# A change to a kernel

A Trainium2 kernel in raw Bass. Each change is traced through the code before it is run; then its result is given, and at the end why.

## The inputs

From the reference program:

~~~python
D_MODEL = 1024
BATCH = 1
SEQ = 512
DEPTH = 1
N_META = 16
BLOCK = 128
PAD = BLOCK - N_META
WINDOW = 128
A_HEADS = 8
A_KV_HEADS = 2
A_HEAD_DIM = 64
B_HEADS = 8
B_HEAD_DIM = 64
B_Q_RANK = 256
B_KV_RANK = 128
IDX_HEADS = 4
IDX_DIM = 64
TOPK_MAX = 256
N_BUCKETS = 32
MAX_DISTANCE = 128
TOTAL_HEADS = A_HEADS + B_HEADS
D_FF = -(-8 * D_MODEL // (3 * 256)) * 256
EPS = 1e-6
NEG = -1e30
IN_WIDTHS = (A_HEADS * A_HEAD_DIM, A_KV_HEADS * A_HEAD_DIM, A_KV_HEADS * A_HEAD_DIM,
             B_Q_RANK, B_KV_RANK, IDX_HEADS * IDX_DIM, IDX_DIM, IDX_HEADS, 2 * D_MODEL)
IN_SPLITS = tuple(sum(IN_WIDTHS[:i + 1]) for i in range(len(IN_WIDTHS) - 1))
D_IN = sum(IN_WIDTHS)
HEAD_DIM = 64
A_HEADS_2 = D_MODEL // 256
A_V_DIM = 2 * HEAD_DIM
A_WIDTH = A_HEADS_2 * A_V_DIM
B_HEADS_2 = D_MODEL // 128
B_KV_HEADS = max(1, B_HEADS_2 // 4)
B_GROUP = B_HEADS_2 // B_KV_HEADS
B_WIDTH = B_HEADS_2 * HEAD_DIM
D_FF_2 = -(-8 * D_MODEL // (3 * 256)) * 256
VA_W = A_WIDTH
def setup_inputs(seed=0):
    out = dict(first_inputs(seed))
    for name, value in second_inputs(seed + 1).items():
        if name != "x":
            out[name + "_2"] = value
    return out
def setup_inputs(seed=0):
    import zlib
    import numpy as np
    out = dict(_drawn_inputs(seed))
    spreads = {}
    factors = {'b_gates': 8.0,
     'q_norm_g': 8.0,
     'kv_norm_g': 4.826,
     'idx_k_ln_g': 3.27,
     'idx_k_ln_b': 5.704,
     'sinks': 8.0,
     'norm_mix_2': 3.536,
     'lambda_q1_2': 8.0,
     'lambda_k1_2': 3.091,
     'subln_gain_2': 6.679,
     'sink_logits_2': 64.0,
     'norm_ffn_2': 4.061,
     'norm_final_2': 8.052,
     'lambda_q2_2': 8.0,
     'lambda_k2_2': 8.0}
    for name, (base, spread) in spreads.items():
        noise = np.random.default_rng([zlib.crc32(name.encode()), seed]).standard_normal(out[name].shape)
        drawn = base * np.exp(spread * noise) if base else spread * noise
        out[name] = jnp.asarray(drawn.astype(out[name].dtype))
    for name, factor in factors.items():
        out[name] = (out[name] * factor).astype(out[name].dtype)
    return out
~~~

## The kernel

This version passes the check below. Parts that the changes do not touch are left out, as marked.

~~~python
from contextlib import ExitStack
import numpy as np
import concourse.bass as bass
from concourse import mybir
F32 = mybir.dt.float32
F32R = mybir.dt.float32r
BF16 = mybir.dt.bfloat16
I32 = mybir.dt.int32
ACT = mybir.ActivationFunctionType
ALU = mybir.AluOpType
AX_X = mybir.AxisListType.X
P = 128
D = 1024
KD = D // P
SEQ = 512
# ... lines 16 to 21 left out
FPARTS = (8, 6, 8)
assert sum(FPARTS) * P == FF
NFH = max(FPARTS)
HD = 64
NH = 8
EPS = 1e-6
NEG = -1e30
TAKEN = -3e38
MASK = 1e30
TOPK = 128
BUCKETS = 32
QSCALE = HD ** -0.5
LAMBDA0 = 0.8 - 0.6
RSQRT_SEED = float(0x5F3759DF)
TOKEN_SUMS = (0, 1, 3, 2)
NEAR = 2 * P
LEN_A = NEAR + P - 1
LEN_B = NKEY + P - 1
WIN2 = 3 * P
DIST = 7 * P
HN_ROW = 576
GATES1_COL = 1476
def bucket(dist):
    exact = BUCKETS // 2
    d = np.maximum(dist, 1).astype(np.float32)
    span = np.float32(np.log(128 / exact))
    large = exact + (np.log(d / np.float32(exact)) / span * np.float32(BUCKETS - exact)).astype(np.int32)
    return np.where(dist < exact, dist, np.minimum(large, BUCKETS - 1))
def bucket_rows():
    out = []
    for length, far in ((LEN_A, P), (LEN_B, 1 << 20)):
        dist = (length - P) - np.arange(length)
        dead = (dist < 0) | (dist >= far)
        hot = np.zeros((BUCKETS + 1, length), np.float32)
        live = np.flatnonzero(~dead)
        hot[bucket(dist[live]), live] = 1.0
        hot[BUCKETS, dead] = 1.0
        out.append(hot)
# ... lines 60 to 66 stand in the diff
    return (l - 1) * sum(counts) + sum(counts[:part])
def gate_pairs(l, part):
    first = gate_pairs_before(l, part)
    return [(p, first + (p - GATE_PLAIN[part]) // 2) for p in range(GATE_PLAIN[part], FPARTS[part], 2)]
def pair_list(l, part):
    return [e for i, n in gate_pairs(l, part) for e in ((i, 2 * n, False), (i + 1, 2 * n + 1, True))]
def before_part(l, part):
    return (l - 1) * sum(FPARTS) + sum(FPARTS[:part])
FPAIRS = FF // P // 2
def first_pair(part):
    return sum(FPARTS[:part]) // 2
def tile_col(part, i):
    return (first_pair(part) + i // 2 + FPAIRS * (i % 2)) * P
def hid_slot(part, i):
    return i // 2 + FPARTS[part] // 2 * (i % 2)
def summed_pairs(part):
    return first_pair(part) + GATE_PLAIN[part] // 2, first_pair(part) + FPARTS[part] // 2
def down_before(l, part):
    return KD * (3 * l - 3 + part)
SUM_DMAS = 16
SUMS_AT = {1: (0, 2, 3, 4, 5, 6, 8, 12, 14), 2: (0, 4, 8, 12, 12, 14, 16, 20, 24)}
PHASES = [("kv1", 4, KD, 1), ("bq1", 2, KD, 1), ("iq1", 2, KD, 1), ("aq1", 4, KD, 2), ("uq1", 4, 2, 1),
          ("gates1", 2 * KD, KD, 1), ("br1", 2 * KD, 4, 1), ("out1", KD, KD, 1),
          *feed_forward(1),
          ("kv2", 10, KD, 1), ("qa2", 4, KD, 1), ("qb2", 4, KD, 2),
          ("gates2", 2 * KD, KD, 1), ("br2", 2 * KD, 4, 1), ("out2", KD, KD, 1),
          *feed_forward(2)]
KC = {n: kc for n, _, kc, _ in PHASES}
PAIRS = {n: s // 2 for n, s, _, _ in PHASES}
LOADS = {n: d for n, _, _, d in PHASES}
PAIR0, LOAD0, AFTER = {}, {}, {}
_pairs = _loads = 0
for _i, (_n, _s, _kc, _d) in enumerate(PHASES):
    PAIR0[_n], LOAD0[_n] = _pairs, _loads
    AFTER[_n] = PHASES[_i + 1][0] if _i + 1 < len(PHASES) else None
    _pairs += _s // 2
    _loads += _s // 2 * _d
POOL_LOW = ("iq1", "aq1", "uq1", "gates1", "qa2", "qb2", "gates2")
# ... lines 105 to 148 left out
def window2_units():
    for i in range(NB):
        lo, hi = max(i - 1, 0), min(i + 1, NB - 1)
        n = hi - lo + 1
        w, m, bias = (0, n * P, META + P) if i == 0 else (0, n * P, META) if i == 2 else (META, 0, 0)
        for h in PAIRED:
            yield i, h, lo, n * P, w, m, bias, [(lo + c, w + P * c) for c in range(n)]
# ... lines 156 to 183 left out
def build(nc, t, out):
    with ExitStack() as ctx:
# ... lines 186 to 326 left out
        ft, o = at("ft", [P, 5, SEQ], o)
# ... lines 328 to 375 left out
        lo = [sem(f"lo{b}") for b in range(2)]
        mm = [sem(f"mm{b}") for b in range(2)]
# ... lines 378 to 392 left out
        lg_mm, lg_taken, lg_used = [sem(n) for n in "lg_mm lg_taken lg_used".split()]
        sel_ok, top_ok = sem("sel_ok"), sem("top_ok")
        th_ok = [sem(f"th_ok{b}") for b in range(2)]
        ph = {}
        for n, unused in (("w1", "meta"), ("la", "es"), ("df", ""), ("w2", "")):
            ph[n] = {k: sem(f"{n}_{k}") for k in "s neg p pt ptx pv meta es on".split() if k != unused}
        oT_mm, o_hi, o_lo = [sem(n) for n in "oT_mm o_hi o_lo".split()]
        mix_ok, mix_hi, mix_lo, t_ok, hid_ok, hid_hi, hid_lo = [
            sem(n) for n in "mix_ok mix_hi mix_lo t_ok hid_ok hid_hi hid_lo".split()]
        h_sq, h_sq2, hg_hi, hg_lo = [sem(n) for n in "h_sq h_sq2 hg_hi hg_lo".split()]
        biasD_ok, biasW_ok, dist_ok, df_sum, y_sq = [
            sem(n) for n in "biasD_ok biasW_ok dist_ok df_sum y_sq".split()]
        recip_ok, kbm_ok = sem("recip_ok"), sem("kbm_ok")
        gate_rest_in, rest_hi = sem("gate_rest_in"), sem("rest_hi")
        hg_ok, xt_sum, xt_hi, xt_lo = [sem(n) for n in "hg_ok xt_sum xt_hi xt_lo".split()]
        sums_in, ws_hi, ws_lo = [sem(n) for n in "sums_in ws_hi ws_lo".split()]
        ws_in = [sem(f"ws_in{half}") for half in range(2)]
        acc_x, acc_y, out_x, out_y, out_z, gate_ok = [sem(n) for n in "acc_x acc_y out_x out_y out_z gate_ok".split()]
        upper_ok = sem("upper_ok")
        fin_gain, fin_rms, fin_out = sem("fin_gain"), sem("fin_rms"), sem("fin_out")
        last_mm, last_add, last_sq, last_sum_ok = sem("last_mm"), sem("last_add"), sem("last_sq"), sem("last_sum_ok")
        fin_t, fin_ok = [sem("fin_t0"), sem("fin_t1")], [sem("fin_ok0"), sem("fin_ok1")]
        block = ctx.enter_context(nc.Block())
        def by_rows(w, k0=0, kc=None):
            v = w.rearrange("(k p) n -> p k n", p=P)
            return v if kc is None else v[:, k0:k0 + kc, :]
        win1, win2 = by_rows(t["w_in"][0]), by_rows(t["w_in_2"][0])
        @block.sync
        def _(sp):
            def load(name, i, b, src, col, piece=0, width=P):
                kc = KC[name]
                slot = stage[:, b, 0:kc * P].rearrange("p (k n) -> p k n", k=kc)
                if piece == 0 and not (name == "kv1" and isinstance(i, int) and i == 0):
                    sp.wait_ge(lo[b], PAIR0[name] + i)
                sp.dma_start(slot[:, :, piece:piece + width], src[:, :, bass.ds(col, width)]).then_inc(w_in[b], 16)
            def load_pair(name, i, q, l, m, pair):
                w = by_rows(w_ffn[l, m])
                load(name, i, 0, w, pair * P)
                if q:
                    sp.wait_ge(ws_lo, 2 * q - 1)
                sp.dma_start(wsum[:, 0:2 * SEQ].rearrange("p (k n) -> p k n", n=P), by_rows(w_sums[l, m, 0])[:, :, pair * P:(pair + 1) * P]).then_inc(ws_in[0], 16)
                sp.wait_ge(lo[1], PAIR0[name] + i)
                sp.dma_start(stage[:, 1, SEQ:2 * SEQ].rearrange("p (k n) -> p k n", n=P),
                             w[:, KD // 2:, (FPAIRS + pair) * P:(FPAIRS + pair + 1) * P]).then_inc(w_in[1], 16)
                if q:
                    sp.wait_ge(ws_lo, 2 * q)
                sp.dma_start(wsum[:, 2 * SEQ:].rearrange("p (k n) -> p k n", n=P), by_rows(w_sums[l, m, 1])[:, :, pair * P:(pair + 1) * P]).then_inc(ws_in[1], 16)
            def load_down(name, i, b, wd, part):
                n = FPARTS[part] // 2
                sp.wait_ge(lo[b], PAIR0[name] + i)
                for half in range(2):
                    rows_ = by_rows(wd, first_pair(part) + FPAIRS * half, n)
                    sp.dma_start(stage[:, b, half * n * P:(half + 1) * n * P].rearrange("p (k n) -> p k n", k=n),
                                 rows_[:, :, bass.ds(i * (2 * P) + b * P, P)]).then_inc(w_in[b], 16)
            kv_cols = (1024, 1408, 512, 640)
            XQ = D // 4
            for q in range(4):
                sp.dma_start(xin[:, :, q * XQ:(q + 1) * XQ], t["x"][0].rearrange("(n p) d -> p n d", p=P)[:, :, q * XQ:(q + 1) * XQ]).then_inc(x_in[q], 16)
                if q == 1:
                    load("kv1", 0, 0, win1, kv_cols[0])
            for name, n in ROWS[1:]:
                src = t[name].rearrange("a (k p) -> (a k) p", p=P) if len(t[name].shape) == 2 else t[name].rearrange("(k p) -> k p", p=P)
                sp.dma_start(rows[ROW[name]:ROW[name] + n, :], src).then_inc(rows_in, 16)
            load("kv1", 0, 1, win1, kv_cols[1])
            sp.dma_start(tab[0:BUCKETS, :], t["rel_bias"]).then_inc(tab_in, 16)
            sp.dma_start(hotA[:], t["hot_a"]).then_inc(tab_in, 16)
            sp.dma_start(hotB[:], t["hot_b"]).then_inc(tab_in, 16)
            for n in range(2, 4):
                load("kv1", 1, n % 2, win1, kv_cols[n])
            sp.dma_start(wuk[:], t["w_uk"][0].rearrange("c h d -> c (h d)")).then_inc(wuk_in, 16)
            sp.dma_start(wuv[:], t["w_uv"][0].rearrange("c h d -> c (h d)")).then_inc(wuk_in, 16)
            for n in range(2):
                load("bq1", 0, n, win1, 768 + n * P)
            for n in range(2):
                load("iq1", 0, n, win1, 1152 + n * P)
            for n in range(4):
                for half in range(2):
                    load("aq1", n // 2, n % 2, win1, (n + 4 * half) * HD, half * HD, HD)
            for n in range(4):
                load("uq1", n // 2, n % 2, by_rows(t["w_uq"][0]), n * P)
                if n == 1:
                    sp.dma_start(stage[:, 0, 2 * P:KD * P].rearrange("p (k n) -> p k n", n=P), win1[:, 2:KD, GATES1_COL:GATES1_COL + P]).then_inc(gate_rest_in, 16)
            def layer_rest(l, win, gates_at, wa, wb, wo, wg, wu, wd):
                if l == 1:
                    sp.wait_ge(lo[0], PAIR0["gates1"])
                    sp.dma_start(stage[:, 0, 0:2 * P].rearrange("p (k n) -> p k n", n=P), win[:, 0:2, gates_at:gates_at + P]).then_inc(w_in[0], 16)
                    load("gates1", 0, 1, win, gates_at + P)
                with sp.Fori(2 - l, PAIRS[f"gates{l}"]) as i:
                    for b in range(2):
                        load(f"gates{l}", i, b, win, i * (2 * P) + (gates_at + b * P))
                with sp.Fori(0, PAIRS[f"br{l}"]) as i:
                    load(f"br{l}", i, 0, by_rows(wa), i * P)
                    load(f"br{l}", i, 1, by_rows(wb), i * P)
                with sp.Fori(0, PAIRS[f"out{l}"]) as i:
                    for b in range(2):
                        load(f"out{l}", i, b, by_rows(wo), i * (2 * P) + b * P)
                for part, ab in enumerate("abc"):
                    f0 = sum(FPARTS[:part])
                    for i in range(GATE_PLAIN[part]):
                        load(f"gu{l}{ab}", i, 0, by_rows(wg), tile_col(part, i))
                        load(f"gu{l}{ab}", i, 1, by_rows(wu), tile_col(part, i))
                    sp.wait_ge(sums_in, 16 * SUM_DMAS * (3 * l - 3 + part + 1))
                    if part == 0:
                        sp.wait_ge(xt_sum, 4 * l)
                    for i, q, up in pair_list(l, part):
                        load_pair(f"gu{l}{ab}", i, q, l, "u" if up else "g", first_pair(part) + (i - up) // 2)
                    with sp.Fori(0, PAIRS[f"dn{l}{ab}"]) as i:
                        for b in range(2):
                            load_down(f"dn{l}{ab}", i, b, wd, part)
            layer_rest(1, win1, GATES1_COL, t["w_branch_a"][0], t["w_branch_b"][0], t["w_out"][0],
                       t["w_ffn_gate"][0], t["w_ffn_up"][0], t["w_ffn_down"][0])
            with sp.Fori(0, PAIRS["kv2"] - 1) as i:
                for b in range(2):
                    load("kv2", i, b, win2, i * (2 * P) + (512 + b * P))
            for b in range(2):
                load("kv2", PAIRS["kv2"] - 1, b, win2, 2048 + b * P)
            with sp.Fori(0, PAIRS["qa2"]) as i:
                for b in range(2):
                    load("qa2", i, b, win2, i * (2 * P) + b * P)
            for n in range(4):
                for half in range(2):
                    load("qb2", n // 2, n % 2, win2, 1536 + (n + 4 * half) * HD, half * HD, HD)
            layer_rest(2, win2, 2304, t["w_branch_a_2"][0], t["w_branch_b_2"][0], t["w_out_2"][0],
                       t["w_ff_gate_2"][0], t["w_ff_up_2"][0], t["w_ff_down_2"][0])
            for n in range(NB):
                by_vector, by_scalar = ((1, 1), (1, 3), (2, 4), (3, 5))[n]
                halves = ((by_vector, by_scalar),) if n % 2 == 0 else ((1, 2), (1, 3)) if n == 1 else ((3, 4), (3, 5))
                for half, (by_vector, by_scalar) in enumerate(halves):
                    sp.wait_ge(fin_ok[0], by_vector)
                    sp.wait_ge(fin_ok[1], by_scalar)
                    cols = slice(half * SEQ, D if len(halves) == 1 else (half + 1) * SEQ)
                    sp.dma_start(out[0, n * P:(n + 1) * P, cols], yout[:, n, cols]).then_inc(fin_out, 16)
            sp.wait_ge(fin_out, (NB + 2) * 16)
        @block.gpsimd
        def _(pool):
            own = Tally(pool, pool_own)
            own.link(pool.memset(ident[:], 0.0))
            own.link(pool.affine_select(out=ident[:], in_=ident[:], compare_op=ALU.not_equal, fill=1.0, base=0,
                                        pattern=[[-1, P]], channel_multiplier=1))
            own.link(pool.memset(mask, MASK))
            own.link(pool.memset(mine8[:], 1.0))
# ... lines 534 to 557 left out
            def low(name, i, b):
                pool.wait_ge(hi[b], PAIR0[name] + i + 1)
                n = KC[name] * P
                pool.tensor_tensor(wl[:, b, 0:n], stage[:, b, 0:n], wh[:, b, 0:n].bitcast(F32), ALU.subtract).then_inc(lo[b], 1)
            def low_pair(name, i):
                low(name, i, 0)
                low(name, i, 1)
            def sum_dmas(l, part, first, last):
# ... lines 566 to 568 left out
                second = slice((FPAIRS + t0) * P, (FPAIRS + t1) * P)
                upper, lower = slice(0, D // 2), slice(D // 2, D)
                for n in range(first, last):
# ... lines 572 to 575 left out
                    to, src = ((s12[upper, cols], w[upper, second]), (s43[lower, cols], w[upper, cols]),
                               (s12[lower, cols], w[lower, second]), (s43[upper, cols], w[lower, cols]),
                               (s12[upper, cols], w[lower, second]), (s43[lower, cols], w[upper, second]),
# ... lines 579 to 600 left out
            for i in range(PAIRS["gates1"]):
# ... lines 602 to 606 left out
                if i == 0:
                    low("gates1", i, 1)
# ... lines 609 to 617 left out
            def feed_sums(l):
                pool.wait_ge(xt_sum, 4 * l - 3)
# ... lines 620 to 622 left out
            for b in range(2):
                pool.wait_ge(mm[b], PAIR0["br1"])
# ... lines 625 to 661 left out
            low("qb2", 0, 0)
            bias_unit(0)
            low("qb2", 0, 1)
            bias_unit(1)
            low("qb2", 1, 0)
            bias_unit(2)
            low("qb2", 1, 1)
# ... lines 669 to 679 left out
            for u in range(2, 16):
# ... lines 681 to 683 left out
                elif u < 4:
# ... lines 685 to 693 left out
        def _(act):
# ... lines 695 to 698 left out
            def high(name, i, b):
                act.wait_ge(w_in[b], 16 * (LOAD0[name] + LOADS[name]) + i * (16 * LOADS[name]))
                if not (name == "kv1" and isinstance(i, int) and i == 0):
                    act.wait_ge(mm[b], PAIR0[name] + i)
                n = KC[name] * P
                act.activation(wh[:, b, 0:n], stage[:, b, 0:n], ACT.Copy).then_inc(hi[b], 1)
            def high_next(name, i, last):
                if not last:
                    high(name, i + 1, 0)
                elif AFTER[name]:
                    high(AFTER[name], 0, 0)
            def only_high(name):
# ... lines 711 to 713 left out
                elif PAIRS[name] > 2:
# ... lines 715 to 791 left out
            act.wait_ge(mm[0], PAIR0["uq1"])
            act.activation(wh[:, 0, 2 * P:KD * P], stage[:, 0, 2 * P:KD * P], ACT.Copy).then_inc(rest_hi, 1)
            act.wait_ge(w_in[0], 16 * (LOAD0["gates1"] + 1))
            act.wait_ge(mm[0], PAIR0["gates1"])
# ... lines 796 to 872 left out
            def branches(l):
                name, m0 = f"br{l}", (l - 1) * KD
                def pair(i, last):
# ... lines 876 to 878 left out
                    else:
                        act.wait_ge(w_in[0], 16 * (LOAD0[f"out{l}"] + 1))
                        act.activation(wh[:, 0, SEQ:2 * SEQ], stage[:, 0, SEQ:2 * SEQ], ACT.Copy).then_inc(rest_hi, 1)
                        act.wait_ge(mm[0], PAIR0[f"out{l}"])
# ... lines 883 to 896 left out
                    act.activation(hg[:, bass.ds(2 * i + b, 1), :], hT[:, bass.ds(2 * i + b, 1), :], ACT.Copy,
                                   scale=gvec[:, bass.ds(2 * i + (grow + b), 1)]).then_inc(hg_ok, 1)
                def pair(i, last):
                    high(name, i, 1)
                    chunk(i, 0)
                    high_next(name, i, last)
                    chunk(i, 1)
                with act.Fori(0, PAIRS[name] - 1) as i:
                    pair(i, False)
                pair(PAIRS[name] - 1, True)
            def sum_high(q, half):
                act.wait_ge(ws_in[half], 16 * (q + 1))
                if q:
                    act.wait_ge(acc_x, 3 * (q - 1) + 2 + half)
                cols = slice(half * KD * P, (half + 1) * KD * P)
                act.activation(wsh[:, cols], wsum[:, cols], ACT.Copy).then_inc(ws_hi, 1)
            def second_high(name, i):
                act.wait_ge(w_in[1], 16 * (LOAD0[name] + LOADS[name]) + i * (16 * LOADS[name]))
                act.wait_ge(mm[1], PAIR0[name] + i)
                act.activation(wh[:, 1, SEQ:2 * SEQ], stage[:, 1, SEQ:2 * SEQ], ACT.Copy).then_inc(hi[1], 1)
            def token_sum_high(l, n):
                act.wait_ge(xt_sum, 4 * (l - 1) + n + 1)
                act.activation(xt[:, 0, TOKEN_SUMS[n]], (ta, tb)[n % 2][:], ACT.Copy).then_inc(xt_hi, 1)
            def inner_high(i, part, f0, inner=ft[:, 4, :]):
                act.wait_ge(hid_ok, f0 + i + 1)
                act.activation(hid[:, 0, hid_slot(part, i), :], inner, ACT.Copy).then_inc(hid_hi, 1)
            def swiglu(l, part):
                name, f0, entries = f"gu{l}{'abc'[part]}", before_part(l, part), pair_list(l, part)
                plain = GATE_PLAIN[part]
                if plain:
                    high(name, 0, 1)
                    high_next(name, 0, False)
                for i in range(plain):
                    if i:
# ... lines 931 to 948 stand in the diff
                def second_tile(i, q, up):
                    if up:
                        inner_high(i, part, f0, inner2[:])
                    else:
                        act.wait_ge(gate_ok, q + 2)
                        act.activation(tanh2[:], ft[:, 2, :], ACT.Tanh, scale=-0.5).then_inc(t_ok, 1)
                for e, (i, q, up) in enumerate(entries):
                    last = e == len(entries) - 1
                    x, _, y, z = pair_banks(up)
                    sum_high(q, 1)
                    act.wait_ge(acc_x, 3 * q + 1)
                    if e:
                        act.wait_ge(ev[0], PAIR0[name] + i)
                    act.activation(part_x[:, 0:HT], x, ACT.Copy).then_inc(out_x, 1)
                    if e:
                        second_tile(*entries[e - 1])
                    act.wait_ge(acc_y, 2 * q + 1)
                    if e:
                        act.wait_ge(ev[1], PAIR0[name] + i)
                    act.activation(part_z[:, HT:], y, ACT.Copy).then_inc(out_y, 1)
                    high_next(name, i, last)
                    act.wait_ge(acc_x, 3 * q + 2)
                    if e:
                        act.wait_ge(upper_ok, q + down_before(l, part))
                    act.activation(part_x[:, HT:], x, ACT.Copy).then_inc(out_x, 1)
                    if not last:
                        sum_high(q + 1, 0)
                    act.wait_ge(mm[1], PAIR0[name] + i + 1)
                    act.activation(part_z[:, 0:HT], z, ACT.Copy).then_inc(out_z, 1)
                    if not last:
                        second_high(name, i + 1)
                    elif part == 2:
                        high(f"dn{l}c", 0, 1)
                    if up:
                        inner_high(i - 1, part, f0)
                    else:
                        act.wait_ge(gate_ok, q + 1)
                        act.activation(ft[:, 1, :], ft[:, 0, :], ACT.Tanh, scale=0.5).then_inc(t_ok, 1)
# ... lines 987 to 1009 left out
            act.wait_ge(mm[1], PAIR0[name])
# ... lines 1011 to 1101 left out
        def _(v):
# ... lines 1103 to 1105 left out
            def low(name, i, b, by_pool=POOL_LOW):
                if name in by_pool:
                    return
                v.wait_ge(hi[b], PAIR0[name] + i + 1)
                n = KC[name] * P
                v.tensor_tensor(wl[:, b, 0:n], stage[:, b, 0:n], wh[:, b, 0:n].bitcast(F32), ALU.subtract).then_inc(lo[b], 1)
            def low_next(name, i, last):
                if not last:
                    low(name, i + 1, 0)
                elif AFTER[name]:
                    low(AFTER[name], 0, 0)
            def done(name, i, b):
                v.wait_ge(mm[b], PAIR0[name] + i + 1)
            def pairs(name, pair, first=0):
                if PAIRS[name] - 1 > first:
                    with v.Fori(first, PAIRS[name] - 1) as i:
# ... lines 1122 to 1154 left out
            def x_low(k):
# ... lines 1156 to 1159 left out
                elif k < 4:
# ... lines 1161 to 1179 left out
            low("kv1", 0, 0)
# ... lines 1181 to 1189 left out
            low("kv1", 0, 1)
# ... lines 1191 to 1209 left out
            low("kv1", 1, 0)
# ... lines 1211 to 1239 left out
            for i in range(2):
                if i:
                    low("kv1", i, 1)
# ... lines 1243 to 1248 left out
            low("bq1", 0, 1)
            take_scaled("bq1", 0, 0, bqT[:, 0, :], R)
            low("iq1", 0, 0, ())
            take_scaled("bq1", 0, 1, bqT[:, 1, :], R)
            low("iq1", 0, 1, ())
# ... lines 1254 to 1273 left out
            low("aq1", 0, 0, ())
# ... lines 1275 to 1280 left out
            low("aq1", 0, 1, ())
# ... lines 1282 to 1292 left out
            low("aq1", 1, 0, ())
# ... lines 1294 to 1299 left out
            low("aq1", 1, 1, ())
# ... lines 1301 to 1338 left out
            v.tensor_tensor(wl[:, 0, 0:2 * P], stage[:, 0, 0:2 * P], wh[:, 0, 0:2 * P].bitcast(F32), ALU.subtract).then_inc(lo[0], 1)
# ... lines 1340 to 1424 left out
            for t in range(len(units) // 2 + 4):
# ... lines 1426 to 1435 left out
                elif t == 1:
# ... lines 1437 to 1447 left out
            low("br1", 0, 0)
            heads_low(1, oB)
            def branches(l):
                name, m0 = f"br{l}", (l - 1) * KD
                def pair(i, last):
# ... lines 1453 to 1458 left out
                    if last:
                        v.wait_ge(hi[0], PAIR0[f"out{l}"] + 1)
                        v.tensor_tensor(wl[:, 0, 0:SEQ], stage[:, 0, 0:SEQ], wh[:, 0, 0:SEQ].bitcast(F32), ALU.subtract).then_inc(lo[0], 1)
# ... lines 1462 to 1469 left out
                    if not last:
                        low(name, i + 1, 1)
# ... lines 1472 to 1474 left out
                low(name, 0, 1)
# ... lines 1476 to 1486 left out
            def out_project(l, norm, hg0, grow):
# ... lines 1488 to 1495 left out
                def pair(i, last):
                    low(name, i, 1)
# ... lines 1498 to 1506 left out
            def token_sum(l, n):
# ... lines 1508 to 1512 left out
                elif n == 1:
                    ins = v.scalar_tensor_tensor(out=tb[:], in0=ta[:], scalar=-1.0, in1=hg[:, upper, HT:], op0=ALU.mult, op1=ALU.subtract)
                elif n == 2:
# ... lines 1516 to 1518 left out
                ins.then_inc(xt_sum, 1)
                v.wait_ge(xt_sum, 4 * (l - 1) + n + 1)
            def token_sum_low(l, n):
                v.wait_ge(xt_hi, 4 * (l - 1) + n + 1)
                m = TOKEN_SUMS[n]
                v.tensor_tensor(xt[:, 1, m], (ta, tb)[n % 2][:], xt[:, 0, m].bitcast(F32), ALU.subtract).then_inc(xt_lo, 1)
                v.wait_ge(xt_lo, 4 * (l - 1) + n + 1)
            def sum_low(q, half):
                v.wait_ge(ws_hi, 2 * q + half + 1)
                cols = slice(half * KD * P, (half + 1) * KD * P)
                v.tensor_tensor(wsl[:, cols], wsum[:, cols], wsh[:, cols].bitcast(F32), ALU.subtract).then_inc(ws_lo, 1)
            def second_low(name, i):
                v.wait_ge(hi[1], PAIR0[name] + i + 1)
                v.tensor_tensor(wl[:, 1, SEQ:2 * SEQ], stage[:, 1, SEQ:2 * SEQ], wh[:, 1, SEQ:2 * SEQ].bitcast(F32), ALU.subtract).then_inc(lo[1], 1)
            def opened(i, f0, gated, tanh):
                v.wait_ge(t_ok, f0 + i + 1)
                dv.link(v.scalar_tensor_tensor(out=gated, in0=tanh, scalar=1.0, in1=gated, op0=ALU.add, op1=ALU.mult))
            def times_up(name, i, f0, gated, between=None):
                if between:
                    between()
                done(name, i, 1)
                v.scalar_tensor_tensor(out=ft[:, 4, :], in0=gated, scalar=0.5, in1=psL[:, 1, :], op0=ALU.mult, op1=ALU.mult).then_inc(hid_ok, 1)
                v.memset(st[:, 11, 0:1], 0.0).then_inc(ev[1], 1)
            def inner_low(i, part, f0, inner=ft[:, 4, :]):
                v.wait_ge(hid_hi, f0 + i + 1)
                v.tensor_tensor(hid[:, 1, hid_slot(part, i), :], inner, hid[:, 0, hid_slot(part, i), :].bitcast(F32), ALU.subtract).then_inc(hid_lo, 1)
            def swiglu(l, part, head=None):
                name, f0, entries = f"gu{l}{'abc'[part]}", before_part(l, part), pair_list(l, part)
                first, q0, _ = entries[0]
                for i in range(first):
                    if i == 0:
                        low(name, i, 1)
                        new_rms(head[0])
                        diagonals_split(diag_r, rs[:, 0:4]).then_inc(diag_ok, 1)
                        token_sum(l, 0)
                        v.wait_ge(bcast, head[1])
                        v.tensor_copy(R, psT[:, 1, :]).then_inc(R_ok, 1)
                        low_next(name, i, False)
# ... lines 1557 to 1566 stand in the diff
                        low_next(name, i, False)
                    opened(i, f0, ft[:, 0, :], ft[:, 1, :])
# ... lines 1569 to 1582 stand in the diff
                    x = pair_banks(up)[0]
                    sum_ = ft[:, 3 if up else 2, :]
                    if up:
                        v.wait_ge(hid_ok, f0 + i)
                    v.wait_ge(acc_x, 3 * q + 3)
                    v.wait_ge(out_y, q + 1)
                    v.wait_ge(out_z, q + 1)
                    v.tensor_tensor(sum_.rearrange("p (a t) -> p a t", a=2), x.unsqueeze(1).broadcast_to([P, 2, HT]),
                                    part_z[:].rearrange("p (a t) -> p a t", a=2), ALU.add).then_inc(ev[1], 1)
                    v.wait_ge(ev[1], PAIR0[name] + i + 1)
                    if up:
                        product_of(1, inner2[:])
                    else:
                        v.tensor_tensor(sum_, sum_, R, ALU.mult).then_inc(gate_ok, 1)
                        v.wait_ge(gate_ok, q + 2)
                def last_steps(i, q, up):
                    if up:
                        inner_low(i - 1, part, f0)
                        inner_low(i, part, f0, inner2[:])
                    else:
                        for m in range(2):
                            v.wait_ge(t_ok, f0 + i + m + 1)
                            v.scalar_tensor_tensor(out=ft[:, 2 * m, :], in0=(ft[:, 1, :], tanh2[:])[m], scalar=1.0, in1=ft[:, 2 * m, :],
                                                   op0=ALU.add, op1=ALU.mult)
                for e, (i, q, up) in enumerate(entries):
                    last = e == len(entries) - 1
                    _, x1, y, _ = pair_banks(up)
                    sum_ = ft[:, 3 if up else 0, :]
                    if e:
                        second_tile(*entries[e - 1])
                    sum_low(q, 1)
                    if e:
                        last_steps(*entries[e - 1])
                    done(name, i, 0)
                    v.wait_ge(out_x, 2 * q + 1)
                    v.tensor_tensor(sum_[:, 0:HT], x1, part_x[:, 0:HT], ALU.add).then_inc(ev[0], 1)
# ... lines 1619 to 1622 left out
                    elif part == 2:
                        low(f"dn{l}c", 0, 1)
                    v.wait_ge(acc_y, 2 * q + 2)
# ... lines 1626 to 1628 left out
                    if up:
                        product_of(0, ft[:, 4, :])
# ... lines 1631 to 1634 left out
            def add_down(l, part, i, b):
# ... lines 1636 to 1638 left out
                v.tensor_tensor(ft[:, 2 * b, :], psL[:, b, :], R, ALU.mult).then_inc(upper_ok, 1)
                v.wait_ge(upper_ok, 2 * i + (2 * gate_pairs_before(l, part + 1) + down_before(l, part) + b + 1))
                v.tensor_tensor(hT[:, n, :], hT[:, n, :], ft[:, 2 * b, :], ALU.add).then_inc(ev[b], 1)
            def down(l, part):
                name, nxt = f"dn{l}{'abc'[part]}", f"gu{l}{'abc'[part + 1]}"
                first, q0, _ = pair_list(l, part + 1)[0]
                def pair(i, last):
                    low(name, i, 1)
                    add_down(l, part, i, 0)
                    low_next(name, i, last)
                    if last:
                        sum_low(q0, 0)
                        second_low(nxt, first)
# ... lines 1652 to 1664 left out
            def end_pair(i, last):
# ... lines 1666 to 1669 left out
                if not last:
                    low("dn1c", i + 1, 1)
# ... lines 1672 to 1676 left out
            low("kv2", 0, 1)
# ... lines 1678 to 1693 left out
            for i in range(PAIRS["kv2"]):
                if i:
                    low("kv2", i, 1)
# ... lines 1697 to 1713 left out
            low("qa2", 0, 1)
# ... lines 1715 to 1726 left out
            for name, dst in (("qa2", qaT), ("qb2", qbT)):
                for i in range(2):
                    if i or name == "qb2":
                        low(name, i, 1)
# ... lines 1731 to 1804 left out
            low("br2", 0, 0)
# ... lines 1806 to 1814 left out
            def last_part(i):
                if i:
                    low("dn2c", i, 1)
# ... lines 1818 to 1821 left out
                if i == PAIRS["dn2c"] - 2:
                    low("dn2c", i + 1, 1)
                add_squares(3, 2 * i + 1, sqacc[:, 0, :], sq[:])
            def add_last(half, b):
                v.wait_ge(last_mm, 2 * half + b + 1)
                x = hT[:, KD - 2 + b, half * HT:(half + 1) * HT]
                scaled = ft[:, 2 * b, half * HT:(half + 1) * HT]
# ... lines 1829 to 1855 left out
        def _(pe):
            def product(name, i, b, x, meta=0, made=None, between={}, order=None):
                pe.wait_ge(lo[b], PAIR0[name] + i + 1)
# ... lines 1859 to 1874 left out
                            ins = pe.matmul(dst, w[:, b, k * P:(k + 1) * P], x[:, part, k, c0:c1], start=done_ + n == 0, stop=done_ == kc - 1 and n == 2)
                ins.then_inc(mm[b], 1)
            def products(name, x, first=0, meta=0, made=None, order=None):
                if made:
                    product(name, first, 0, x, made=made, order=order)
                    product(name, first, 1, x)
                    first += 1
                if PAIRS[name] - first > 2:
                    with pe.Fori(first, PAIRS[name]) as i:
                        for b in range(2):
                            product(name, i, b, x, meta=meta)
                else:
                    for i in range(first, PAIRS[name]):
                        for b in range(2):
                            product(name, i, b, x, meta=meta)
            def half_product(dst, weights, c0, x, add=False):
                whi, wlo = weights
                for k in range(KD // 2):
                    cols = slice(c0 + k * P, c0 + (k + 1) * P)
                    for n, (w, part) in enumerate(((whi, 0), (whi, 1), (wlo, 0))):
                        ins = pe.matmul(dst, w[:, cols], x(part, k), start=not add and k + n == 0, stop=k == KD // 2 - 1 and n == 2, skip_group_check=True)
                return ins
            def tile_pair(l, part, e, i, q, up):
                name = f"gu{l}{'abc'[part]}"
                first, second, mixed = (wh[:, 0], wl[:, 0]), (wh[:, 1], wl[:, 1]), (wsh[:], wsl[:])
                x, x1, y, z = pair_banks(up)
                def rows_of(k0, t0):
                    return lambda part, k: hn[:, part, k0 + k, META + t0:META + t0 + HT]
                def token_sums(m):
                    return lambda part, k: xt[:, part, m, k, :]
                pe.wait_ge(lo[0], PAIR0[name] + i + 1)
                for b in range(2):
                    pe.wait_ge(ev[b], PAIR0[name] + i - 1)
                if e >= 2:
# ... lines 1909 to 1922 stand in the diff
                pe.wait_ge(out_x, 2 * q + 2)
                half_product(x, mixed, 3 * SEQ, token_sums(2), add=True).then_inc(acc_x, 1)
            def sums(which, col):
                for n in range(NB):
                    ins = pe.matmul(psT[:, 1, col + n:col + n + 1], which[:, n * P:(n + 1) * P], ones[:, 0:1], start=True, stop=True)
                return ins
            def spread_split(bank, d):
                for part in range(2):
                    ins = pe.matmul(psT[:, bank, :], ones_r[:], d[:, part].rearrange("p n c -> p (n c)"), start=part == 0, stop=part == 1)
                return ins
            def spread_rms(bank, d):
                return pe.matmul(psT[:, bank, :], ones[:], d.rearrange("p n c -> p (n c)"), start=True, stop=True)
            def at_work(count):
                for _ in range(count):
                    pe.transpose(psS[:, 0, 0:P], ident[:], ident[:])
            pe.wait_ge(pool_own, 2)
            at_work(6)
            pe.wait_ge(consts, 1)
            pe.wait_ge(g1_in, 16)
            pe.transpose(psT[:, 1, 0:KD], rows[0:KD, :], ident[0:KD, 0:KD]).then_inc(gvec_t, 1)
            at_work(4)
            def meta_columns():
                pe.wait_ge(meta_in, 32)
                for l in range(2):
                    for k in range(KD):
                        c = l * P + k * META
                        ins = pe.transpose(psT[:, 0, c:c + META], metain[:, l, k * P:(k + 1) * P], ident[0:META, 0:META])
                ins.then_inc(meta_t, 1)
            def other_gains():
                pe.wait_ge(rows_in, 16 * (len(ROWS) - 1))
                pe.wait_ge(gvec_ok, 1)
                pe.transpose(psT[:, 1, 0:NROWS], rows[:], ident[0:NROWS, 0:NROWS]).then_inc(gvec_t, 1)
            def x_columns(k0, k1):
                for k in range(k0, k1):
# ... lines 1957 to 1960 left out
                    elif k >= 6:
# ... lines 1962 to 1977 left out
            pe.wait_ge(lo[0], PAIR0["kv1"] + 1)
# ... lines 1979 to 1988 left out
            ins.then_inc(mm[0], 1)
# ... lines 1990 to 2002 left out
            products("kv1", hn, first=1, meta=1)
# ... lines 2004 to 2028 left out
            def logits(t):
                def unit():
                    if t == 0:
                        pe.wait_ge(key_taken, 2)
                    elif t >= 2:
# ... lines 2034 to 2054 left out
            def gate_quarters(l, j, part):
# ... lines 2056 to 2058 left out
                for quarter in mine:
                    i, b = divmod(quarter // 4, 2)
                    k0 = quarter % 4 * (KD // 4)
                    if k0 == 0:
                        pe.wait_ge(lo[b], PAIR0[name] + i + 1)
# ... lines 2064 to 2067 left out
                    if k0 + KD // 4 == KD:
                        ins.then_inc(mm[b], 1)
# ... lines 2070 to 2113 left out
            def head_keys(c):
# ... lines 2115 to 2117 left out
                elif c == 1:
# ... lines 2119 to 2126 left out
            def head_values(c):
# ... lines 2128 to 2130 left out
                elif c == 0:
                    pe.wait_ge(kz_even, 3)
                    pe.wait_ge(kz_odd, 3)
                elif c == 2:
# ... lines 2135 to 2188 left out
            for t in range(len(units) // 2 + 3):
# ... lines 2190 to 2194 left out
                elif t == 1:
# ... lines 2196 to 2207 left out
            def layer_rest(l, ssq0, norm):
# ... lines 2209 to 2227 left out
                for i in range(1, GATE_PLAIN[0]):
# ... lines 2229 to 2249 left out
            products("kv2", hn, first=1, meta=1)
# ... lines 2251 to 2266 left out
            products("qa2", hn, first=1)
# ... lines 2268 to 2311 left out
            for j in range(len(units) + 4):
                if j == 0:
                    pe.wait_ge(kbm_ok, 1)
                elif j < len(units) and j % 2 == 0:
                    pe.wait_ge(p["neg"], j)
                for u in (j, j + 1) if j < len(units) and j % 2 == 0 else ():
# ... lines 2318 to 2322 left out
                    elif i == NB - 1:
                        keys = kbm[r, NEAR:NKEY]
                    elif wcol == META:
# ... lines 2326 to 2376 left out
            first = PAIRS[name] - 1
            product(name, 0, 0, hid, made=(hid_lo, before_part(2, 2)), order=[hid_slot(2, i) for i in range(FPARTS[2])])
            product(name, 0, 1, hid)
            for i in range(1, first):
                for b in range(2):
                    product(name, i, b, hid)
            for half in range(2):
                for b in range(2):
                    if half == 0:
                        pe.wait_ge(lo[b], PAIR0[name] + first + 1)
                        pe.wait_ge(ev[b], PAIR0[name] + first)
# ... lines 2388 to 2428 left out
~~~

## The check

Each version is built for the chip and then run in the instruction-level simulator with its race detector on. The run must end, and the outputs must be finite and agree with the reference within bounds. A version can fail by a data race, a semaphore race, a deadlock, NaN or inf, wrong values, a read of memory that it has not written, or a refusal by the build. The simulator fills memory that was never written with NaN and refuses most reads of bytes that still belong to an earlier tile.

## Change 1, to the kernel above

~~~diff
--- before.py
+++ after.py
@@ -60,7 +60,7 @@
     return out
 def feed_forward(l):
     return [f for ab, n in zip("abc", FPARTS) for f in ((f"gu{l}{ab}", 2 * n, KD, 1), (f"dn{l}{ab}", KD, n, 2))]
-GATE_PLAIN = (4, 0, 0)
+GATE_PLAIN = (2, 0, 0)
 assert all((n - m) % 2 == 0 for n, m in zip(FPARTS, GATE_PLAIN))
 def gate_pairs_before(l, part):
     counts = [(n - m) // 2 for n, m in zip(FPARTS, GATE_PLAIN)]
@@ -931,18 +931,16 @@
                         high_next(name, i, False)
                     act.wait_ge(ev[0], PAIR0[name] + i + 1)
                     act.activation(ft[:, 1, :], ft[:, 0, :], ACT.Tanh, scale=0.5).then_inc(t_ok, 1)
-                    if i < 2:
-                        token_sum_high(l, i)
-                    elif i == 2:
-                        token_sum_high(l, 3)
+                    token_sum_high(l, i)
                     if i < plain - 1:
                         high(name, i + 1, 1)
                     else:
+                        token_sum_high(l, 2)
+                        token_sum_high(l, 3)
+                    inner_high(i, part, f0)
+                    if i == plain - 1:
                         sum_high(entries[0][1], 0)
                         second_high(name, entries[0][0])
-                    if i == 1:
-                        token_sum_high(l, 2)
-                    inner_high(i, part, f0)
                 if not plain:
                     sum_high(entries[0][1], 0)
                     second_high(name, entries[0][0])
@@ -1557,10 +1555,6 @@
                         v.wait_ge(R_ok, head[1])
                     elif i == 1:
                         token_sum(l, 1)
-                    elif i == 2:
-                        token_sum_low(l, 1)
-                    elif i == 3:
-                        token_sum_low(l, 3)
                     done(name, i, 0)
                     v.tensor_tensor(ft[:, 0, :], psL[:, 0, :], R, ALU.mult).then_inc(ev[0], 1)
                     if i:
@@ -1569,14 +1563,15 @@
                     if i == 1:
                         token_sum_low(l, 0)
                         token_sum(l, 2)
-                    elif i == 2:
+                        token_sum_low(l, 1)
                         token_sum(l, 3)
+                    times_up(name, i, f0, ft[:, 0, :], (lambda: low(name, i + 1, 1)) if i < first - 1 else None)
+                    inner_low(i, part, f0)
+                    if i == first - 1:
                         token_sum_low(l, 2)
-                    elif i == first - 1:
+                        token_sum_low(l, 3)
                         sum_low(q0, 0)
                         second_low(name, first)
-                    times_up(name, i, f0, ft[:, 0, :], (lambda: low(name, i + 1, 1)) if i < first - 1 else None)
-                    inner_low(i, part, f0)
                 def product_of(m, inner):
                     v.scalar_tensor_tensor(out=inner, in0=ft[:, 2 * m, :], scalar=0.5, in1=ft[:, 3, :], op0=ALU.mult, op1=ALU.mult).then_inc(hid_ok, 1)
                 def second_tile(i, q, up):
@@ -1909,14 +1904,22 @@
                     pe.wait_ge(upper_ok, q - 1 + down_before(l, part))
                     pe.wait_ge(out_z, q - 1)
                 half_product(x, first, 0, rows_of(0, 0)).then_inc(acc_x, 1)
-                pe.wait_ge(ws_lo, 2 * q + 1)
-                pe.wait_ge(xt_lo, 4 * l)
-                half_product(y, mixed, 0, token_sums(0)).then_inc(acc_y, 1)
-                half_product(x1, first, SEQ, rows_of(KD // 2, 0)).then_inc(mm[0], 1)
+                if part == 0 and e == 0:
+                    half_product(x1, first, SEQ, rows_of(KD // 2, 0)).then_inc(mm[0], 1)
+                    pe.wait_ge(lo[1], PAIR0[name] + i + 1)
+                    pe.wait_ge(xt_lo, 4 * l)
+                    half_product(z, second, SEQ, token_sums(3)).then_inc(mm[1], 1)
+                    pe.wait_ge(ws_lo, 2 * q + 1)
+                    half_product(y, mixed, 0, token_sums(0)).then_inc(acc_y, 1)
+                else:
+                    pe.wait_ge(ws_lo, 2 * q + 1)
+                    half_product(y, mixed, 0, token_sums(0)).then_inc(acc_y, 1)
+                    half_product(x1, first, SEQ, rows_of(KD // 2, 0)).then_inc(mm[0], 1)
                 pe.wait_ge(out_x, 2 * q + 1)
                 half_product(x, mixed, SEQ, token_sums(1), add=True).then_inc(acc_x, 1)
-                pe.wait_ge(lo[1], PAIR0[name] + i + 1)
-                half_product(z, second, SEQ, token_sums(3)).then_inc(mm[1], 1)
+                if part or e:
+                    pe.wait_ge(lo[1], PAIR0[name] + i + 1)
+                    half_product(z, second, SEQ, token_sums(3)).then_inc(mm[1], 1)
                 pe.wait_ge(ws_lo, 2 * q + 2)
                 pe.wait_ge(out_y, q + 1)
                 half_product(y, mixed, 2 * SEQ, rows_of(KD // 2, HT), add=True).then_inc(acc_y, 1)
~~~

### Trace

1. The hunks in order.
   - `GATE_PLAIN` goes from (4, 0, 0) to (2, 0, 0). This moves pair counts, `entries`, q, and the SP, PE, ACT and DVE loops of part 0.
   - ACT plain loop: `token_sum_high` 0 and 1 follow the tanh of tiles 0 and 1, with 2 and 3 after tile 1. `sum_high` and `second_high` go after `inner_high`. Touches `xt`, `xt_hi`, `wsh`, `ws_hi`, `wh[:, 1]`, `hi[1]`.
   - DVE, first hunk: the `token_sum_low` calls of i == 2 and i == 3 go.
   - DVE, second hunk: at i == 1 the order is low 0, sum 2, low 1, sum 3, `times_up`, `inner_low`, low 2, low 3, `sum_low`, `second_low`. Touches `ta`, `tb`, `xt`, `xt_sum`, `xt_lo`, `ws_lo`, `lo[1]`.
   - PE: for part 0, e == 0, the order becomes x, x1, z, y, x add, y add, x add. Touches `mm`, `acc_x`, `acc_y` and the four banks of `pair_banks`.

2. Counts under the new constant. Part 0 has pairs at p = 2, 4, 6, so layer 1 gives (2, 0), (4, 1), (6, 2). `pair_list` gives six entries: (2, 0, gate), (3, 1, up), ..., (7, 5, up). Per layer there are 3 + 3 + 4 = 10 pairs, and `gate_pairs_before(2, 0)` = 10. The assert holds, since 8 - 2 = 6 is even. Plain tiles 0 and 1 take `tile_col` 0 and FPAIRS*P, both of pair 0; the first entry loads pair 0 + 2 // 2 = 1. `summed_pairs(0)` is (1, 4), so summed columns cover pairs 1 to 3. Weights and counts agree.

3. Does `sums_in` still reach its target? SP waits 16 * 16 * 1 = 256 for layer 1, part 0. `SUM_DMAS` counts DMAs per part and does not depend on the number of columns. The lines issuing those DMAs are left out, so nothing is concluded against them.

4. Does the PE reorder break an accumulation? The Trainium skill's PSUM page states that a `first_mm` matmul clears the bits of its whole bank over the quadrants written. In the passing order x1 starts between the start and later adds of both x and y, and z starts while x and y are also still open. Hence neither x1 nor z can share a bank with x or y there. In the new order x1 and z start between x and its adds, before y starts. x1 and z are single closed groups, so the sums are kept. The lines of `pair_banks` itself are left out.

5. Does the token-sum order spoil `ta` or `tb`? `token_sum_low(0)` waits for `xt_hi` 1 and its own `xt_lo` before `token_sum(2)` writes again. `token_sum_low(1)` waits for `xt_hi` 2 before `token_sum(3)`. Both scratch tiles alternate by n % 2, so each overwrite follows the last reader. That closes.

6. Can the first pair's weights arrive? SP, part 0, runs two plain loads per slot and then
   `sp.wait_ge(sums_in, ...)`, `if part == 0: sp.wait_ge(xt_sum, 4 * l)`,
   and only afterwards `load_pair` for tile 2, whose first act is `load(name, i, 0, ...)`, incrementing `w_in[0]`. For layer 1 that load needs `xt_sum` >= 4, thus all four token sums.

7. Who waits for that load on ACT? In `swiglu`, before the loop: `high(name, 0, 1)` and `high_next(name, 0, False)`, the latter being `high(name, 1, 0)`. In the loop, `if i:` is followed by `high_next(name, i, False)`, then the wait on `ev[0]` and the tanh with `t_ok`. Trip i = 0 skips it: tanh of tile 0, `token_sum_high(l, 0)`, `high(name, 1, 1)`, `inner_high(0)`. Trip i = 1 begins with `high(name, 2, 0)`, which waits for
   `w_in[0]` >= 16 * (LOAD0 + 1) + 2 * 16 = 16 * (LOAD0 + 3).
   The plain tiles supply two loads into slot 0, so `w_in[0]` stands at 16 * (LOAD0 + 2). The third is the `load_pair` load of step 6. ACT therefore stops ahead of the tanh of tile 1 until `xt_sum` is 4.

8. Where does DVE reach `xt_sum` = 4? Trip 0 has `token_sum(l, 0)`, giving 1. Trip 1 begins with `token_sum(l, 1)`, giving 2. Then `done(name, 1, 0)`, the `ev[0]` product, `if i: low_next(name, i, False)`, `opened(1, ...)`, and only then `token_sum(l, 2)` and `token_sum(l, 3)`. `low_next(name, 1, False)` is `low(name, 2, 0)`; "gu1a" is not in `POOL_LOW`, so DVE waits for `hi[0]` >= PAIR0 + 3. That increment is the ACT copy blocked in step 7. Independently, `opened(1)` waits for `t_ok` >= f0 + 2, from a tanh also behind that ACT wait.

9. Could another increment break the ring? `xt_sum` is incremented on the printed DVE lines only through `token_sum`, whose sums 2 and 3 lie after the blocked `low`. `w_in[0]` is counted exactly per phase by `LOAD0` and `LOADS`; the SP program is printed whole, and its next increment is behind the `xt_sum` wait. `hi[0]` for tile 2 comes from that same ACT call. Each engine's stream is sequential at its own wait, so nothing later can run ahead of it.

10. The old constant as a comparison: with four plain tiles, `high(name, 4, 0)` comes on trip 3, while `token_sum(l, 3)` ran on DVE trip 2, before DVE's own `low(name, 4, 0)` on trip 3. SP was already released. With two plain tiles, the last sums sit on the same trip as the wait for the first pair, and after it. The ring is new: SP waits for DVE, DVE for ACT, ACT for SP.

11. Weighing: bank order, counts and scratch reuse raise no fault in the printed lines. The ring of steps 6 to 9 occurs in layer 1, part 0, on every schedule, with values 2 of 4 on `xt_sum` and one load short on `w_in[0]`. The reordered PE products of step 4 come after it, since they need `lo[0]` of tile 2. The forecast is that the run never ends: a deadlock before the first paired tile.

Verdict before the run: it deadlocks (chance of passing: 3 in 100).

### Result

The version deadlocked.

~~~text
DeadlockException: Deadlock detected!
simulate(): machine quiescent with 9 timeline(s) still parked — deadlock:
  Core 0: DVE waits for ACT, ACT waits for SP, SP waits for DVE.
  The program has branches, so an instruction said to be still to come may never run.
  Core 0: DVE is stuck at I-5433 (TensorTensor, kernel.py:1109): hi0 (Sem102) is 30 and must be >= 31. ACT I-2204 (Activation, kernel.py:704) would add 1, but comes 1 instruction after I-2203, where ACT is stuck; 75 more instructions would add to it.
  Core 0: ACT is stuck at I-2203 (EventSemaphore, just before kernel.py:704): w_in0 (Sem100) is 512 and must be >= 528. SP I-302 (DMACopy, kernel.py:427) would add 16, but comes 1 instruction after I-301, where SP is stuck; 63 more instructions would add to it.
  Core 0: SP is stuck at I-301 (EventSemaphore, just before kernel.py:427): xt_sum (Sem230) is 2 and must be >= 4. DVE I-5440 (TensorScalarPtr, kernel.py:1514) would add 1, but comes 4 instructions after I-5433, where DVE is stuck; 5 more instructions would add to it.
  Core 0: PE is stuck at I-9952 (EventSemaphore, just before kernel.py:1890): lo0 (Sem104) is 30 and must be >= 31. PL I-1245 (TensorTensor, kernel.py:561) would add 1, but comes 4 instructions after I-1239, where PL is stuck; 78 more instructions would add to it.
  Core 0: PL is stuck at I-1239 (Memset, kernel.py:633): ev1 (Sem109) is 2
~~~

## Trying a fix

Steps 6 to 9 found this ring: ACT stands at `w_in0` 512 of 528, DVE at `hi0` 30 of 31, SP at `xt_sum` 2 of 4. The repair tried here lets the first paired `stage` load precede the `xt_sum` wait, while the `wsum` load stays behind it.

~~~diff
--- before.py
+++ after.py
@@ -429,4 +429,6 @@
                 w = by_rows(w_ffn[l, m])
                 load(name, i, 0, w, pair * P)
+                if q == 2 * gate_pairs_before(l, 0):
+                    sp.wait_ge(xt_sum, 4 * l)
                 if q:
                     sp.wait_ge(ws_lo, 2 * q - 1)
@@ -493,6 +495,4 @@
                         load(f"gu{l}{ab}", i, 1, by_rows(wu), tile_col(part, i))
                     sp.wait_ge(sums_in, 16 * SUM_DMAS * (3 * l - 3 + part + 1))
-                    if part == 0:
-                        sp.wait_ge(xt_sum, 4 * l)
                     for i, q, up in pair_list(l, part):
                         load_pair(f"gu{l}{ab}", i, q, l, "u" if up else "g", first_pair(part) + (i - up) // 2)
~~~

The `stage` load needs only `lo[0]`, which trip 0 supplies, so `w_in0` reaches 528, then `hi0` 31, and DVE goes on to sums 2 and 3. The `wsum` load still follows all four sums, and q is 0 or 20 exactly once per layer. The remaining risk is the PE reorder against the hidden `pair_banks`, and Pool's wait on `ev1`, whose line is cut. Both look likely to hold. Chance of passing: 82 in 100.

The patched version passed the check.

The run confirms the repair for layers 1 and 2 in the simulator; the patched version was not run on a chip. It cures the ring, and gives up no part of the change. "The `stage` load needs only `lo[0]`" is too narrow: the printed `sp.wait_ge(sums_in, ...)` still comes first. The forecast guessed at the left-out `pair_banks` and Pool lines. The PE reorder was not tested alone.

## Why change 1 failed

The code gives the rule: each engine's stream stops at its own unmet semaphore wait, so nothing later in that stream can release another engine. Before the change, four plain tiles were loaded ahead of the `xt_sum` wait, and all four sums ran by trip 2, ahead of the first paired `low` on trip 3. What the wait protects for `wsum` is not printed. A chip would hang too, since the waits themselves are unsatisfiable.

The trace in hindsight. The forecast was right. Steps 6 to 8 decided it, and step 9 closed the other sources of increments. Step 10's account of the old order holds as well.

Step 3 left the `sums_in` DMAs open and step 4 left `pair_banks` unseen; both rested on left-out lines. The patched version keeps the two-tile plan, the token-sum order and the PE reorder, and it passes, so those doubts are settled for the simulator. No second fault showed.

To carry over. When a change moves a queue's wait, the loads around it or the increments that it awaits, list which loads sit behind that wait and check that the awaited increments do not depend on one of them, directly or through another engine.
